# A change to a kernel

A Trainium2 kernel in raw Bass. Each change is traced through the code before it is run; then its result is given, and at the end why.

## The inputs

From the reference program:

~~~python
D_MODEL = 1024
BATCH = 1
SEQ = 512
DEPTH = 1
CHUNK = 64
Q_BLOCK = 128
EPS = 1e-6
NEG_INF = -1e30
MLA_HEADS = 8
MLA_Q_RANK = 384
MLA_KV_RANK = 256
MLA_NOPE_DIM = 64
MLA_ROPE_DIM = 32
MLA_V_DIM = 64
ROPE_BASE = 10000.0
SWA_Q_HEADS = 16
SWA_KV_HEADS = 2
SWA_GROUP = SWA_Q_HEADS // SWA_KV_HEADS
SWA_HEAD_DIM = 64
SWA_WINDOW = 128
SWA_WINDOW_CHUNKS = SWA_WINDOW // CHUNK
REL_BUCKETS = 32
REL_MAX_DIST = 128
D_FF = 2816
N_BRANCHES = 2
IN_SIZES = (MLA_Q_RANK, MLA_KV_RANK, MLA_ROPE_DIM,
            SWA_Q_HEADS * SWA_HEAD_DIM, SWA_KV_HEADS * SWA_HEAD_DIM, SWA_KV_HEADS * SWA_HEAD_DIM)
D_IN = sum(IN_SIZES)
IN_SPLIT_POINTS = tuple(int(s) for s in np.cumsum(IN_SIZES)[:-1])
MLA_OUT = MLA_HEADS * MLA_V_DIM
SWA_OUT = SWA_Q_HEADS * SWA_HEAD_DIM
kernel_name = "chunk_causal_hybrid_mla_swa_block"
_drawn_inputs = setup_inputs
def setup_inputs(seed: int = 0) -> dict:
    key = jax.random.key(seed)
    ks = jax.random.split(key, 24)
    def dense(k, fan_in, fan_out):
        return jax.random.normal(k, (DEPTH, fan_in, fan_out), jnp.float32) * fan_in ** -0.5
    def gain(k, dim):
        return 1.0 + 0.01 * jax.random.normal(k, (DEPTH, dim), jnp.float32)
    return {
        "x": jax.random.normal(ks[0], (BATCH, SEQ, D_MODEL), jnp.float32),
        "ffn1_norm": gain(ks[1], D_MODEL),
        "ffn1_w1": dense(ks[2], D_MODEL, D_FF),
        "ffn1_w3": dense(ks[3], D_MODEL, D_FF),
        "ffn1_w2": dense(ks[4], D_FF, D_MODEL),
        "mix_norm": gain(ks[5], D_MODEL),
        "w_in": dense(ks[6], D_MODEL, D_IN),
        "mla_q_norm": gain(ks[7], MLA_Q_RANK),
        "mla_w_uq": dense(ks[8], MLA_Q_RANK, MLA_HEADS * (MLA_NOPE_DIM + MLA_ROPE_DIM)),
        "mla_kv_norm": gain(ks[9], MLA_KV_RANK),
        "mla_w_ukv": dense(ks[10], MLA_KV_RANK, MLA_HEADS * (MLA_NOPE_DIM + MLA_V_DIM)),
        "rel_table": 0.5 * jax.random.normal(ks[11], (REL_BUCKETS, SWA_Q_HEADS), jnp.float32),
        "swa_sinks": 0.5 * jax.random.normal(ks[12], (DEPTH, SWA_Q_HEADS), jnp.float32),
        "w_gate": dense(ks[13], D_MODEL, N_BRANCHES * D_MODEL),
        "w_o_mla": dense(ks[14], MLA_OUT, D_MODEL),
        "w_o_swa": dense(ks[15], SWA_OUT, D_MODEL),
        "w_out": dense(ks[16], D_MODEL, D_MODEL),
        "ffn2_norm": gain(ks[17], D_MODEL),
        "ffn2_w1": dense(ks[18], D_MODEL, D_FF),
        "ffn2_w3": dense(ks[19], D_MODEL, D_FF),
        "ffn2_w2": dense(ks[20], D_FF, D_MODEL),
        "final_norm": 1.0 + 0.01 * jax.random.normal(ks[21], (D_MODEL,), jnp.float32),
    }
def setup_inputs(seed=0):
    import zlib
    import numpy as np
    out = dict(_drawn_inputs(seed))
    spreads = {}
    factors = {'ffn1_norm': 8.0,
     'mix_norm': 8.0,
     'mla_q_norm': 22.916,
     'mla_kv_norm': 25.453,
     'swa_sinks': 8.0,
     'ffn2_norm': 47.033,
     'final_norm': 30.078,
     'rel_table': 3.924}
    for name, (base, spread) in spreads.items():
        noise = np.random.default_rng([zlib.crc32(name.encode()), seed]).standard_normal(out[name].shape)
        drawn = base * np.exp(spread * noise) if base else spread * noise
        out[name] = __import__('jax').numpy.asarray(drawn.astype(out[name].dtype))
    for name, factor in factors.items():
        out[name] = (out[name] * factor).astype(out[name].dtype)
    return out
~~~

## The kernel

This version passes the check below. Parts that the changes do not touch are left out, as marked.

~~~python
import concourse.bass as bass
from concourse import mybir
from contextlib import ExitStack
import numpy as np
D, S, FF = 1024, 512, 2816
P = 128
KD = D // P
EPS = 1e-6
CHUNK = 64
NC = S // CHUNK
TT = S // P
NEG = -1e30
QR, KVR, ROPE, NOPE, VD = 384, 256, 32, 64, 64
MH = 8
SH, SKV, SD = 16, 2, 64
SG = SH // SKV
BUCKETS, MAX_DIST = 32, 128
BAND = 2 * CHUNK
NDIST = BAND + CHUNK - 1
PARTS = (8, 8, 6)
UNIT = 8 * P
LINE = 4 * S
STAGED, SPLIT = 4, 2
U_KS, U_VS, U_QS, U_LAT, U_KPE, U_UK, U_UV, U_UQ, U_GATE, U_OA, U_OB, U_OUT, U_MIX = (
    0, 1, 2, 10, 15, 16, 17, 18, 21, 37, 41, 49, 57)
G_QS, G_LAT, G_SUM, G_SPREAD, G_KPE, G_UK, G_UV, G_UQ, G_GATE, G_OA, G_OB, G_OUT, G_MIX = (
    2, (10, 11, 12, 14, 16), {"kv": 13, "q": 18}, {"kv": 15, "q": 23}, 17, 19, 24, 28, 36, 52, 60, 68, 76)
FFN_UNITS = 2 * sum(PARTS) + KD * len(PARTS)
MIX_U = MIX_G = FFN_UNITS
FFN2_U, FFN2_G = MIX_U + U_MIX, MIX_G + G_MIX
UNITS = FFN2_U + FFN_UNITS
LAST_F = PARTS[-1]
# ... lines 33 to 38 stand in the diff
    def halves(kind, t):
        return [(kind, t, 0), (kind, t, 1)]
    pieces = (halves("latent", 0) + halves("latent", 1) + halves("latent", 2) + [("sum", 0, "kv")]
              + [("latent", 3, 0), ("root", 0, "kv"), ("latent", 3, 1), ("spread", 0, "kv"), ("latent", 4, 0),
                 ("round", 0, "kv"), ("latent", 4, 1), ("rest", 0, "kv")] + halves("kpe", 0)
              + [("sum", 0, "q"), ("uk", 0, 0), ("uk", 1, 0), ("root", 0, "q"), ("uk", 2, 0), ("uk", 3, 0),
# ... lines 45 to 47 left out
    for t in range(2 * KD - 1):
        later += halves("gate", t)
# ... lines 50 to 82 left out
def used_up(kind, t, part):
# ... lines 84 to 86 left out
    last = {"latent": part == 1, "kpe": part == 1, "uk": t == 3, "uv": t == 3, "gate": part == 1}.get(kind, False)
    return {"latent": U_LAT + t, "kpe": U_KPE, "uk": U_UK, "uv": U_UV, "gate": U_GATE + t}[kind] if last else None
def trunk_layer(nc, x_t, gains, ffn1_w1, ffn1_w3, ffn1_w2, ffn2_w1, ffn2_w3, ffn2_w2, w_in, w_kpe, w_uk,
# ... lines 90 to 93 left out
    bias_rows = nc.dram_tensor("bias_rows", [SH, CHUNK, NDIST], f32)
    with ExitStack() as ctx:
        def sb(name, shape, dt=f32, scope=ctx, align=32):
            return scope.enter_context(nc.sbuf_tensor(name, shape, dt, align_bytes=align))
        def sem(name):
            return ctx.enter_context(nc.semaphore(name))
        var, rstd, corr, minus_half = (sb(n, [P, TT]) for n in ("var", "rstd", "corr", "minus_half"))
        gain = sb("gain", [P, 4 * KD + 5, 1])
        sink = sb("sink", [P, 2, 4])
        smax, nmax, den, rden, sinkd = (sb(n, [P, 2, 4]) for n in ("smax", "nmax", "den", "rden", "sinkd"))
        idn = sb("idn", [P, P])
        one = sb("one", [P, P])
        xg_hi = sb("xg_hi", [P, KD, S], f32r, align=LINE)
        xg_lo = sb("xg_lo", [P, KD, S], f32r, align=LINE)
        w_hi = sb("w_hi", [P, SPLIT, UNIT], f32r, align=LINE)
        w_lo = sb("w_lo", [P, SPLIT, UNIT], f32r, align=LINE)
        x = sb("x", [P, KD, S])
        staged = sb("staged", [P, STAGED, UNIT])
        rms = sb("rms", [P, S])
        acc = sb("acc", [P, 2, S])
        sq = sb("sq", [P, 2, S])
        diag = sb("diag", [P, TT, P])
        rope_sb = sb("rope_sb", [P, S])
        bias = sb("bias", [P, SG // 2, SKV, BAND])
        with ExitStack() as ffn:
            h_hi = sb("h_hi", [P, max(PARTS), S], f32r, ffn, align=LINE)
            h_lo = sb("h_lo", [P, max(PARTS), S], f32r, ffn, align=LINE)
            a_rms = sb("a_rms", [P, 2, S], f32, ffn)
            silu = sb("silu", [P, 2, S], f32, ffn)
            hid = sb("hid", [P, 2, S], f32, ffn)
            hot = sb("hot", [BUCKETS, NDIST], f32, ffn)
            rel = sb("rel", [BUCKETS, SH], f32, ffn)
            rel_rows = sb("rel_rows", [SH, NDIST], f32, ffn)
            end_hi = sb("end_hi", [P, KD, LAST_F * P], f32r, ffn, align=LINE)
            end_lo = sb("end_lo", [P, KD, LAST_F * P], f32r, ffn, align=LINE)
# ... lines 129 to 148 left out
        mask_sb = sb("mask_sb", [P, P])
# ... lines 150 to 152 left out
        bank = [ctx.enter_context(nc.psum_tensor(f"bank{b}", [P, S], f32)) for b in range(8)]
        O_BANK, S_BANK, T_BANK, RMS_BANK, SUM_BANK = 2, 4, 6, 6, 7
        def filler_bank(r):
            return bank[(3, 0, 1)[(r - G_LAT[0]) % 3]]
        staged_in = [sem(f"staged_in{n}") for n in range(STAGED)]
        hi_done, lo_done = sem("hi_done"), sem("lo_done")
        grp_ready = sem("grp_ready")
        grp_read = sem("grp_read")
# ... lines 161 to 167 stand in the diff
            sem("ss_ready"), sem("var_step"), sem("var_ready"), sem("root_ready"))
        rstd_step, diag_ready = sem("rstd_step"), sem("diag_ready")
        rms_banked, rms_ready = sem("rms_banked"), sem("rms_ready")
        tanh_done, silu_step, h_hi_done, h_ready = sem("tanh_done"), sem("silu_step"), sem("h_hi_done"), sem("h_ready")
        rel_banked, rel_copied, rows_out, bias_in = sem("rel_banked"), sem("rel_copied"), sem("rows_out"), sem("bias_in")
        lat_hi_done, lat_ready = sem("lat_hi_done"), sem("lat_ready")
        kpe_step, kpe_ready, ks_clear = sem("kpe_step"), sem("kpe_ready"), sem("ks_clear")
        vband_banked, vband_ready = sem("vband_banked"), sem("vband_ready")
        s_ready, s_step, max_ready, exp_done = sem("s_ready"), sem("s_step"), sem("max_ready"), sem("exp_done")
        den_step, swa_rden = sem("den_step"), sem("swa_rden")
        swa_probs, mla_probs = sem("swa_probs"), sem("mla_probs")
        t_ready, t_read, pv_done, o_read = sem("t_ready"), sem("t_read"), sem("pv_done"), sem("o_read")
        swa_hi_done, swa_ready = sem("swa_hi_done"), sem("swa_ready")
        om_hi_done, om_ready = sem("om_hi_done"), sem("om_ready")
        gate_tanh = sem("gate_tanh")
        sum_made, sum_hi_done, sum_ready = sem("sum_made"), sem("sum_hi_done"), sem("sum_ready")
        end_hi_done, end_lo_done = sem("end_hi_done"), sem("end_lo_done")
        end_ready, end_read, end_sq, end_acc, end_clear = (
            sem("end_ready"), sem("end_read"), sem("end_sq"), sem("end_acc"), sem("end_clear"))
        end_summed, end_var, end_root, end_step, end_diag, end_spread, end_rms = (
            sem("end_summed"), sem("end_var"), sem("end_root"), sem("end_step"), sem("end_diag"),
            sem("end_spread"), sem("end_rms"))
        out_scaled, dve_made, pool_made, out_sent = (
            sem("out_scaled"), sem("dve_made"), sem("pool_made"), sem("out_sent"))
        NORM_TILES = (KD, KD, KVR // P, QR // P, KD)
        NORM_X1, NORM_MIX, NORM_KV, NORM_Q, NORM_X2 = range(5)
# ... lines 194 to 198 left out
        LATENT = {"kv": (NORM_KV, (0, 1)), "q": (NORM_Q, (2, 3, 4))}
# ... lines 200 to 202 left out
        END_SUM, END_RMS = (7, 5), (6, 4)
        END_COLS = TT // HALVES
        M_SCALE = float(NOPE + ROPE) ** -0.5
        FFNS = ((0, 0, 0, ffn1_w1, ffn1_w3, ffn1_w2), (FFN2_U, FFN2_G, sum(PARTS), ffn2_w1, ffn2_w3, ffn2_w2))
        def loop(eng, n, body, first=0, last=0):
            for i in range(first):
                body(i)
            if n - last - first == 1:
                body(first)
            elif n - last > first:
                with eng.Fori(first, n - last) as i:
                    body(i)
            for i in range(n - last, n):
                body(i)
        def wait_past(eng, semaphore, value):
            if not isinstance(value, int) or value > 0:
                eng.wait_ge(semaphore, value)
        def half_cols(half):
            return slice(half * HALF, (half + 1) * HALF)
        def norm_rows(t):
            return slice(t * P, (t + 1) * P)
        def query_keys(i):
            return (i + 1) * P
        def m_step(n):
# ... lines 227 to 257 stand in the diff
                            load(w2[4 * i + j, :, f0 * P:(f0 + nf) * P], ub + j, i)
# ... lines 259 to 266 stand in the diff
                for pair in range(SG // 2):
                    src = bass.AP(bias_rows, (2 * pair + half) * CHUNK * NDIST + CHUNK - 1,
                                  [[NDIST - 1, CHUNK], [SG * CHUNK * NDIST, SKV], [1, BAND]])
                    sp.dma_start(bias[half * CHUNK:(half + 1) * CHUNK, pair], src).then_inc(bias_in, 16)
            u = MIX_U
            for t in range(2):
                load(w_in[5 + t], u + U_KS + t)
            def tiles_of(w, first_unit):
                def body(i):
                    for j in range(4):
                        load(w[4 * i + j], MIX_U + first_unit + j, i)
# ... lines 278 to 291 left out
            for half in range(HALVES):
                made = ((dve_made, 3, 0, 3), (pool_made, 2, 6, 8), (dve_made, 6, 3, 6))
                for semaphore, count, first, end in made:
                    sp.wait_ge(semaphore, count + (len(DVE_OUT) if semaphore is dve_made else len(POOL_OUT)) * half)
# ... lines 296 to 299 left out
        def _(pool):
# ... lines 301 to 304 left out
            def add_square(n, t, i=0):
                s = sq_base[n] + t
                pool.wait_ge(acc_clear, n + 1)
                pool.wait_ge(sq_done, s + 1 + 4 * i)
                wait_past(pool, acc_done, s + 4 * i)
                pool.tensor_tensor(acc[:, n % 2, :], acc[:, n % 2, :], sq[:, s % 2, :], ALU.add)\
                    .then_inc(acc_done, 1)
            def root(n):
                if n in (NORM_KV, NORM_Q):
                    pool.wait_ge(grp_read, summed_at[n][1])
                else:
                    pool.wait_ge(var_ready, spread_at[n])
                pool.wait_ge(half_ready, 1)
                pool.tensor_tensor(rstd[:, :], var[:, :], minus_half[:, :], ALU.pow).then_inc(root_ready, 1)
            def ffn_program(fb, n, of, bring=None):
# ... lines 320 to 322 left out
                for p, nf in enumerate(PARTS):
# ... lines 324 to 329 left out
                    loop(pool, nf // 2, hidden_lo)
                    fb += nf
                    if p == 0 and bring:
                        bring()
                if n is not None:
                    clear_acc(n)
                    loop(pool, 2, lambda i: [add_square(n, t, i) for t in range(4)], first=1)
            def send_bias_rows():
                pool.wait_ge(rel_copied, 1)
                src = rel_rows[:, :].unsqueeze(1).to_broadcast([SH, CHUNK, NDIST])
# ... lines 340 to 347 stand in the diff
            for n in (NORM_KV, NORM_Q):
                clear_acc(n)
            root(NORM_MIX)
            own = [root_ready, NORM_MIX + 1]
            def alone(semaphore, value):
                pool.wait_ge(*own)
                own[:] = [semaphore, value]
            def normalise(n):
                alone(swa_probs, n + 1)
                pool.wait_ge(swa_rden, n + 1)
                tiles = probs[:, n % 2, :].rearrange("p (t k) -> p t k", t=4)
                pool.tensor_tensor(tiles, tiles, rden[:, n % 2, :].unsqueeze(2).to_broadcast([P, 4, P]), ALU.mult)\
                    .then_inc(swa_probs, 1)
            def filler(kind, t, part):
                rope_rows = slice(NOPE, NOPE + ROPE)
                if kind == "latent" and part == 1:
                    n, first = (NORM_KV, 0) if t < 2 else (NORM_Q, 2)
# ... lines 365 to 383 left out
            def summed_lo(i):
                for j in range(4):
                    pool.wait_ge(sum_hi_done, j + 1 + 4 * i)
                    pool.tensor_tensor(summed[:, 4 * i + j, 1, :], gsum[:, j % 2, :],
                                       summed[:, 4 * i + j, 0, :].bitcast(f32), ALU.subtract).then_inc(sum_ready, 1)
# ... lines 389 to 400 left out
            def root_end(half):
                cols = slice(half * END_COLS, (half + 1) * END_COLS)
                pool.wait_ge(end_var, 2 * half + 2)
                pool.tensor_tensor(rstd[:, cols], var[:, cols], minus_half[:, cols], ALU.pow).then_inc(end_root, 1)
            def make_out(half):
                pool.wait_ge(out_scaled, KD * (half + 1))
                pool.wait_ge(end_rms, half + 1)
                for k in POOL_OUT:
                    pool.tensor_tensor(x[:, k, half_cols(half)], x[:, k, half_cols(half)], rms[:, half_cols(half)],
                                       ALU.mult).then_inc(pool_made, 1)
            add_end(0, range(KD - 1))
            root_end(0)
            add_end(1, range(5))
            make_out(0)
            add_end(1, range(5, KD - 1))
            root_end(1)
# ... lines 417 to 436 stand in the diff
                nc.scalar.activation(sq[:, s % 2, :], src, ACT.Square).then_inc(sq_done, 1)
            def square_free(n, t, i=0):
                wait_past(act, acc_done, sq_base[n] + t - 1 + 4 * i)
            def scale_hi(layer, t, i=0):
                k = 4 * i + t
                nc.scalar.activation(xg_hi[:, k, :], x[:, k, :], ACT.Copy,
                                     scale=gain[:, layer * KD + k, :]).then_inc(xg_hi_done, 1)
            def up_tile(u, g, f, j, i):
                split_hi(u + SPLIT, i)
                act.wait_ge(grp_read, g + 1 + 4 * i)
                nc.scalar.activation(silu[:, j, :], a_rms[:, j, :], ACT.Tanh, scale=0.5).then_inc(tanh_done, 1)
                split_hi(u + 1 + SPLIT, i)
                act.wait_ge(grp_read, g + 2 + 4 * i)
                nc.scalar.activation(h_hi[:, 2 * i + j, :], hid[:, j, :], ACT.Copy).then_inc(h_hi_done, 1)
            def end_split(k):
                u = LAST_U + k
                act.wait_ge(staged_in[u % STAGED], 16 * (u // STAGED + 1))
                nc.scalar.activation(end_hi[:, k, :], staged[:, u % STAGED, 0:LAST_F * P], ACT.Copy)\
                    .then_inc(end_hi_done, 1)
            def down_tiles(u, g, n, layer, i):
                for j in range(4):
                    split_hi(u + j + SPLIT, i)
                    if n is None:
                        continue
                    square_free(n, j, i)
                    act.wait_ge(grp_read, g + j + 1 + 4 * i)
                    if layer is not None:
                        scale_hi(layer, j, i)
                    square(n, x[:, 4 * i + j, :], j, i)
            def ffn_program(u, g, fb, n, layer):
                for p, nf in enumerate(PARTS):
                    def up(i):
# ... lines 469 to 475 stand in the diff
                            nc.scalar.activation(silu[:, j, :], a_rms[:, j, :], ACT.Tanh, scale=0.5)\
                                .then_inc(tanh_done, 1)
                            if j == 1:
                                split_hi(u + 3 + SPLIT)
                            act.wait_ge(grp_read, g + 2 * j + 2)
                            nc.scalar.activation(h_hi[:, j, :], hid[:, j, :], ACT.Copy).then_inc(h_hi_done, 1)
                        with act.Fori(1, nf // 2) as i:
                            up(i)
                    else:
                        loop(act, nf // 2, up, last=1 if u + 2 * nf == LAST_U else 0)
                    u, g, fb = u + 2 * nf, g + 2 * nf, fb + nf
                    if u == LAST_U:
                        return
# ... lines 489 to 511 stand in the diff
                b = bank[S_BANK + n % 2]
                act.wait_ge(max_ready, n + 1)
                if n >= 2:
                    act.wait_ge(t_ready, n - 1)
                if n < W_STEPS:
# ... lines 517 to 525 left out
            def read_transposed(n):
                cols = S if n < W_STEPS else query_keys(m_step(n)[1])
# ... lines 528 to 532 left out
            def read_output(n):
                if n < W_STEPS and n % 2 == 1:
                    act.wait_ge(pv_done, n + 1)
                    nc.scalar.activation(qs[:, :, n // 2, :, :],
                                         bank[O_BANK][:, :].rearrange("p (a b c) -> p a b c", a=4, b=2),
                                         ACT.Copy).then_inc(o_read, 1)
                elif n in PAIR_END:
                    pair = PAIR_END[n]
# ... lines 541 to 548 left out
            def filler(kind, t, part):
                if kind == "latent" and part == 1:
                    n, first = (NORM_KV, 0) if t < 2 else (NORM_Q, 2)
# ... lines 552 to 645 left out
        def _(dve):
# ... lines 647 to 650 left out
            def split_lo(u, i=0):
                if isinstance(i, int) and u + 4 * i >= LAST_U:
                    end_split(u + 4 * i - LAST_U)
                    return
                dve.wait_ge(hi_done, u + 1 + 4 * i)
                nc.vector.tensor_tensor(w_lo[:, u % SPLIT, :], staged[:, u % STAGED, :],
                                        w_hi[:, u % SPLIT, :].bitcast(f32), ALU.subtract).then_inc(lo_done, 1)
            def scale_lo(layer, t, i=0):
                k = 4 * i + t
                dve.wait_ge(xg_hi_done, KD * layer + t + 1 + 4 * i)
                nc.vector.scalar_tensor_tensor(out=xg_lo[:, k, :], in0=x[:, k, :],
                                               scalar=gain[:, layer * KD + k, :],
                                               in1=xg_hi[:, k, :].bitcast(f32), op0=ALU.mult, op1=ALU.subtract)\
                    .then_inc(xg_ready, 1)
            def variance(n, b, signal):
                dve.wait_ge(*summed_at[n])
                nc.vector.tensor_scalar(var[:, :], b[:, 0:TT], 1.0 / norm_width[n], EPS, ALU.mult, ALU.add)\
                    .then_inc(signal, 1)
            def rstd_columns(n):
                step = 3 * n
                def done(ins):
                    nonlocal step
                    ins.then_inc(rstd_step, 1)
                    step += 1
                    dve.wait_ge(rstd_step, step)
                dve.wait_ge(root_ready, n + 1)
                if n == 0:
                    dve.wait_ge(table_in, 1)
                done(nc.vector.tensor_tensor(corr[:, :], rstd[:, :], rstd[:, :], ALU.mult))
                done(nc.vector.scalar_tensor_tensor(out=corr[:, :], in0=corr[:, :], scalar=-0.5, in1=var[:, :],
                                                    op0=ALU.mult, op1=ALU.mult))
                done(nc.vector.scalar_tensor_tensor(out=rstd[:, :], in0=corr[:, :], scalar=1.5, in1=rstd[:, :],
                                                    op0=ALU.add, op1=ALU.mult))
                nc.vector.tensor_tensor(diag[:, :, :], idn[:, :].unsqueeze(1).to_broadcast([P, TT, P]),
                                        rstd[:, :].unsqueeze(2).to_broadcast([P, TT, P]), ALU.mult)\
                    .then_inc(diag_ready, 1)
            def read_rms(n):
                dve.wait_ge(rms_banked, spread_at[n])
                nc.vector.tensor_copy(rms[:, :], bank[RMS_BANK][:, :]).then_inc(rms_ready, 1)
                dve.wait_ge(rms_ready, spread_at[n])
            def read_a(g, j, i):
                dve.wait_ge(grp_ready, g + 1 + 4 * i)
                nc.vector.tensor_tensor(a_rms[:, j, :], bank[g % 4][:, :], rms[:, :], ALU.mult).then_inc(grp_read, 1)
            def finish_silu(f, j, i):
                dve.wait_ge(tanh_done, f + 1 + 2 * i)
                nc.vector.scalar_tensor_tensor(out=silu[:, j, :], in0=silu[:, j, :], scalar=1.0, in1=a_rms[:, j, :],
                                               op0=ALU.add, op1=ALU.mult).then_inc(silu_step, 1)
                dve.wait_ge(silu_step, 2 * f + 1 + 4 * i)
                nc.vector.tensor_tensor(silu[:, j, :], silu[:, j, :], rms[:, :], ALU.mult).then_inc(silu_step, 1)
            def read_b(g, f, j, i):
                dve.wait_ge(grp_ready, g + 1 + 4 * i)
                dve.wait_ge(silu_step, 2 * f + 2 + 4 * i)
                wait_past(dve, h_ready, f - 1 + 2 * i)
                nc.vector.tensor_tensor(hid[:, j, :], bank[g % 4][:, :], silu[:, j, :], ALU.mult).then_inc(grp_read, 1)
# ... lines 705 to 710 left out
            def down_tiles(u, g, factor, layer, i):
                for j in range(4):
                    k = 4 * i + j
                    dve.wait_ge(grp_ready, g + j + 1 + 4 * i)
                    nc.vector.scalar_tensor_tensor(out=x[:, k, :], in0=bank[(g + j) % 4][:, :], scalar=factor,
                                                   in1=x[:, k, :], op0=ALU.mult, op1=ALU.add).then_inc(grp_read, 1)
                    split_lo(u + j + SPLIT, i)
                    if layer is not None:
                        scale_lo(layer, j, i)
            def ffn_program(u, g, fb, layer, n, bring=None):
                for p, nf in enumerate(PARTS):
                    def up(i):
# ... lines 723 to 735 stand in the diff
                            finish_silu(fb + j, j, 0)
                            read_b(g + 2 * j + 1, fb + j, j, 0)
                        split_lo(u + 3 + SPLIT)
                        with dve.Fori(1, nf // 2) as i:
                            up(i)
                    else:
                        loop(dve, nf // 2, up, last=1 if u + 2 * nf == LAST_U else 0)
                    u, g, fb = u + 2 * nf, g + 2 * nf, fb + nf
                    if u == LAST_U:
                        return
# ... lines 746 to 767 stand in the diff
            def scores(n):
                b = bank[S_BANK + n % 2]
                def done(ins):
                    ins.then_inc(s_step, 1)
                    steps[0] += 1
                    dve.wait_ge(s_step, steps[0])
# ... lines 774 to 776 left out
                if n < W_STEPS:
                    c, half = n // 2, n % 2
                    tiles = b[:, :].rearrange("p (t k) -> p t k", t=4)
# ... lines 780 to 819 left out
            def filler(kind, t, part):
# ... lines 821 to 830 left out
                elif kind == "spread":
                    n, tiles = LATENT[part]
# ... lines 833 to 961 left out
            def variance_end(half):
                cols, base, step = end_columns(half), END_COLS * half, 3 * half
# ... lines 964 to 991 left out
            for half in range(HALVES):
                for k in range(KD):
# ... lines 994 to 997 left out
                    nc.vector.scalar_tensor_tensor(out=x[:, k, half_cols(half)], in0=bank[(LAST_G + n) % 4][:, 0:HALF],
                                                   scalar=0.25, in1=x[:, k, half_cols(half)],
                                                   op0=ALU.mult, op1=ALU.add).then_inc(end_read, 1)
# ... lines 1001 to 1007 left out
        def _(pe):
            def three(o, w_cols, u, hi, lo, start, stop):
                wh, wl = w_hi[:, u % SPLIT, w_cols], w_lo[:, u % SPLIT, w_cols]
                nc.tensor.matmul(o, wh, hi, start=start, stop=False)
                nc.tensor.matmul(o, wh, lo, start=False, stop=False)
                return nc.tensor.matmul(o, wl, hi, start=False, stop=stop)
            def unit_ready(u, i=0):
                pe.wait_ge(lo_done, u + 1 + 4 * i)
            def bank_free(g, i=0):
                wait_past(pe, grp_read, g - 3 + 4 * i)
                return bank[g % 4]
            def product(u, g, src, nk, i=0, arrive=None):
                unit_ready(u, i)
                o = bank_free(g, i)[:, :]
                for k in range(nk):
                    if arrive:
                        pe.wait_ge(arrive[0], arrive[1] + k + 1)
                    last = three(o, slice(k * P, (k + 1) * P), u, *src(k), k == 0, k == nk - 1)
                last.then_inc(grp_ready, 1)
            def pair_product(u, g, src, nk, i=0, arrive=None):
# ... lines 1028 to 1040 stand in the diff
                            last = three(bank[(g + j) % 4][:, :], slice(k * P, (k + 1) * P), u + j, *src(k),
                                         k == 0, k == nk - 1)
                        if half == 1:
                            last.then_inc(grp_ready, 1)
            def from_x(k):
                return xg_hi[:, k, :], xg_lo[:, k, :]
            def from_hidden(k):
# ... lines 1048 to 1053 stand in the diff
                                            start=True, stop=True)
                last.then_inc(signal, 1)
            def spread_rms(n, b=None, signal=None):
                b, signal = (bank[RMS_BANK], rms_banked) if b is None else (b, signal)
                pe.wait_ge(diag_ready, n + 1)
                nc.tensor.matmul(b[:, :], one[:, :], diag[:, :, :].rearrange("p a b -> p (a b)"),
                                 start=True, stop=True).then_inc(signal, 1)
            def ffn_program(u, g, fb, layer, n, bring=None):
                for p, nf in enumerate(PARTS):
# ... lines 1063 to 1072 stand in the diff
                        product(u + 3, g + 3, from_x, KD)
                        with pe.Fori(1, nf // 2) as i:
                            up(i)
                    else:
                        loop(pe, nf // 2, up)
                    u, g = u + 2 * nf, g + 2 * nf
                    if u == LAST_U:
                        return
                    def down(i):
                        for j in range(4):
                            product(u + j, g + j, from_hidden, nf, i, arrive=(h_ready, fb) if j == 0 else None)
                    loop(pe, KD // 4, down)
                    u, g, fb = u + KD, g + KD, fb + nf
            def relative_bias():
# ... lines 1087 to 1093 stand in the diff
                b = bank[S_BANK + n % 2]
                if n < 2:
                    pe.wait_ge(vband_ready, 2)
                    pe.wait_ge(grp_read, g + G_QS + 4 * (n + 1))
                else:
                    pe.wait_ge(exp_done, n - 1)
                if n < W_STEPS:
                    c, half = n // 2, n % 2
                    for j in range(2):
                        pair = 2 * half + j
                        last = nc.tensor.matmul(b[:, j * 2 * BAND:(j + 1) * 2 * BAND],
                                                qs[:, pair, c, :, :].rearrange("p a b -> p (a b)"),
                                                ks[:, :, c * CHUNK:c * CHUNK + BAND], start=True, stop=True)
                    last.then_inc(s_ready, 1)
# ... lines 1108 to 1116 left out
            for w in range(U_QS, U_LAT):
# ... lines 1118 to 1120 left out
                if w == 3:
                    pe.wait_ge(grp_read, g + U_VS + 1)
                    pe.wait_ge(rel_copied, 1)
                    for c in range(NC):
                        last = nc.tensor.transpose(bank[S_BANK + c // 4][:, (c % 4) * P:(c % 4 + 1) * P],
# ... lines 1126 to 1129 left out
            def transposes(n):
# ... lines 1131 to 1137 left out
                for t in range(4 if n < W_STEPS else m_step(n)[1] + 1):
                    to = (t % 2) * 2 + t // 2 if n < W_STEPS else t
                    last = nc.tensor.transpose(b[:, to * P:(to + 1) * P], probs[:, n % 2, t * P:(t + 1) * P], idn[:, :])
                last.then_inc(t_ready, 1)
            def swa_values(n):
# ... lines 1143 to 1146 left out
                for h in range(SKV):
                    rows = slice(h * SD, (h + 1) * SD)
                    last = nc.tensor.matmul(bank[O_BANK][rows, half * 2 * P:(half + 1) * 2 * P], vband[:, n // 2, rows],
# ... lines 1150 to 1171 left out
            def half_product(uu, r, half):
# ... lines 1173 to 1175 left out
                for k in range(4 * half, 4 * half + 4):
                    last = three(filler_bank(r)[:, :], slice(k * P, (k + 1) * P), uu, *from_x(k), k == 0, k == KD - 1)
                if half == 1:
                    last.then_inc(grp_ready, 1)
            def filler(kind, t, part):
# ... lines 1181 to 1190 left out
                elif kind == "uk":
# ... lines 1192 to 1194 left out
                    for k in range(2):
                        last = three(o, slice((2 * t + k) * P, (2 * t + k + 1) * P), u + U_UK, *latent(k),
                                     k == 0, k == 1)
                    last.then_inc(grp_ready, 1)
                elif kind == "uv":
# ... lines 1200 to 1202 left out
                    for k in range(2):
# ... lines 1204 to 1207 left out
                        last = nc.tensor.matmul(o, cl, vh, start=False, stop=k == 1)
                    last.then_inc(grp_ready, 1)
                elif kind == "uq":
                    o = next_bank(G_UQ + t)[:, :]
                    pe.wait_ge(lat_ready, 5)
                    for k in range(3):
                        tile = 3 * t + k
                        unit_ready(u + U_UQ + tile // 8)
                        last = three(o, slice((tile % 8) * P, (tile % 8 + 1) * P), u + U_UQ + tile // 8,
# ... lines 1217 to 1237 left out
            for d in range(KD):
# ... lines 1239 to 1243 left out
                for k in range(4):
                    tile = d % 2 * 4 + k
                    last = three(o, slice(tile * P, (tile + 1) * P), uu, om[:, 0, k, :], om[:, 1, k, :], k == 0, k == 3)
# ... lines 1247 to 1260 left out
            def end_product(half, k):
# ... lines 1262 to 1268 left out
                for f in range(LAST_F):
# ... lines 1270 to 1272 left out
                    hi, lo = h_hi[:, f, half_cols(half)], h_lo[:, f, half_cols(half)]
                    nc.tensor.matmul(o, end_hi[:, k, w_cols], hi, start=f == 0, stop=False)
                    nc.tensor.matmul(o, end_hi[:, k, w_cols], lo, start=False, stop=False)
                    last = nc.tensor.matmul(o, end_lo[:, k, w_cols], hi, start=False, stop=f == LAST_F - 1)
                last.then_inc(end_ready, 1)
            def sum_end(half):
                pe.wait_ge(end_acc, (KD - 1) * (half + 1))
                for t in range(END_COLS):
                    last = nc.tensor.matmul(bank[END_SUM[half]][:, t:t + 1], acc_end[:, half, norm_rows(t)], one[:, 0:1],
# ... lines 1282 to 1311 left out
    onehot = (np.arange(BUCKETS)[:, None] == buckets()[None, :]).astype(np.float32)
# ... lines 1313 to 1315 left out
    rope = np.concatenate([np.ones((NOPE, S)), cos, cos, -sin, sin]).astype(np.float32)
    mask = np.zeros((P, P), np.float32)
    mask[:CHUNK, CHUNK:] = NEG
    return dict(ident=np.eye(P, dtype=np.float32), ones=np.ones((P, P), np.float32), onehot=onehot, rope=rope, mask=mask)
# ... lines 1320 to 1344 left out
    gains = np.concatenate([columns(a[k].reshape(-1)) for k in
                            ("ffn1_norm", "mix_norm", "ffn2_norm", "final_norm", "mla_kv_norm", "mla_q_norm")], axis=1)
    head = np.arange(SH).reshape(SKV, 2, 2, 2).transpose(3, 1, 2, 0).reshape(2, 2, 4)
    sinks = np.repeat(a["swa_sinks"][0][head], CHUNK, axis=0)
# ... lines 1349 to 1352 left out
    out.update(w_in=tiles(big), w_kpe=kpe.reshape(KD, P, P).transpose(1, 0, 2).reshape(P, -1),
               w_uk=uk.transpose(1, 0, 2).reshape(P, -1), w_uv=uv.reshape(P, -1), w_uq=uq.reshape(3, P, UNIT),
               w_gate=gate.reshape(16, P, D), w_oa=oa.reshape(4, P, UNIT), w_ob=tiles(ob), w_out=tiles(a["w_out"][0]),
               rel_table=a["rel_table"], sinks=sinks)
# ... lines 1357 to 1372 left out
~~~

## The check

Each version is built for the chip and then run in the instruction-level simulator with its race detector on. The run must end, and the outputs must be finite and agree with the reference within bounds. A version can fail by a data race, a semaphore race, a deadlock, NaN or inf, wrong values, a read of memory that it has not written, or a refusal by the build. The simulator fills memory that was never written with NaN and refuses most reads of bytes that still belong to an earlier tile.

## Change 1, to the kernel above

~~~diff
--- before.py
+++ after.py
@@ -33,6 +33,8 @@
 LAST_U, LAST_G = UNITS - KD, FFN2_G + FFN_UNITS - KD
 HALVES, HALF = 2, S // 2
 AHEAD = 4
+FIRST = ((0, 2), (2, 4), (4, 8))
+WARM, WARM_COLS = 4, 256
 W_STEPS, M_STEPS = NC * 2, MH * TT
 STEPS = W_STEPS + M_STEPS
 def fillers():
@@ -161,7 +163,8 @@
         x_in = [sem(f"x_in{n}") for n in range(KD)]
         gain_in, const_in, rel_in, half_ready, table_in = (
             sem("gain_in"), sem("const_in"), sem("rel_in"), sem("half_ready"), sem("table_in"))
-        first_in, first_hi, first_lo = sem("first_in"), sem("first_hi"), sem("first_lo")
+        first_in = [sem(f"first_in{n}") for n in range(4)]
+        first_hi, first_lo, zero_made, early_in = sem("first_hi"), sem("first_lo"), sem("zero_made"), sem("early_in")
         xg_hi_done, xg_ready = sem("xg_hi_done"), sem("xg_ready")
         sq_done, acc_done, acc_clear = sem("sq_done"), sem("acc_done"), sem("acc_clear")
         ss_ready, var_step, var_ready, root_ready = (
@@ -227,31 +230,35 @@
             m = n - W_STEPS
             return m // (2 * TT) * 2 + m % 2, m // 2 % TT
         PAIR_END = {W_STEPS + 2 * TT * (pair + 1) - 1: pair for pair in range(MH // 2)}
+        first_whi, first_wlo = (v[:, :, :].rearrange("p a b -> p (a b)") for v in (end_hi, end_lo))
+        first_sq = [v[:, n, :] for v in (sq, a_rms, silu, hid) for n in range(2)]
+        def first_cols(n):
+            return slice(FIRST[n][0] * P, FIRST[n][1] * P)
+        def first_split(u, n):
+            return slice(u * UNIT + FIRST[n][0] * P, u * UNIT + FIRST[n][1] * P)
+        def first_load(eng, u, n):
+            signal = staged_in[u] if n == 2 else first_in[2 * n + u]
+            eng.dma_start(staged[:, u, first_cols(n)], (ffn1_w1, ffn1_w3)[u][0][:, first_cols(n)]).then_inc(signal, 16)
         block = ctx.enter_context(nc.Block())
         @block.sync
         def _(sp):
             def load(src, u, i=0):
                 wait_past(sp, lo_done, u - STAGED + 1 + 4 * i)
                 cols = int(np.prod(src.shape[1:]))
-                begin = UNIT // 2 if isinstance(i, int) and u + i == 0 else 0
-                sp.dma_start(staged[:, u % STAGED, begin:cols], src[:, begin:cols]).then_inc(staged_in[u % STAGED], 16)
+                sp.dma_start(staged[:, u % STAGED, 0:cols], src).then_inc(staged_in[u % STAGED], 16)
             def ffn_loads(ub, w1, w3, w2):
                 f0 = 0
                 for nf in PARTS:
                     def up(i):
                         for j in range(2):
                             load(w1[f0 + 2 * i + j], ub + 2 * j, i)
-                            if isinstance(i, int) and ub + i == 0 and j == 0:
-                                for k in range(1, KD // 2):
-                                    sp.dma_start(x[:, k, :], x_t[:, k, :]).then_inc(x_in[k], 16)
                             load(w3[f0 + 2 * i + j], ub + 2 * j + 1, i)
-                            if isinstance(i, int) and ub + i == 0 and j == 0:
-                                for k in range(KD // 2, KD):
-                                    sp.dma_start(x[:, k, :], x_t[:, k, :]).then_inc(x_in[k], 16)
-                                for to, of in ((one, ones), (idn, ident), (rope_sb, rope), (mask_sb, mask),
-                                               (sink, sinks)):
-                                    sp.dma_start(to.ap(), of).then_inc(const_in, 16)
-                    loop(sp, nf // 2, up, first=1 if ub == 0 else 0)
+                    if ub == 0:
+                        first_loads()
+                        with sp.Fori(1, nf // 2) as i:
+                            up(i)
+                    else:
+                        loop(sp, nf // 2, up)
                     ub += 2 * nf
                     def down(i):
                         for j in range(4):
@@ -259,8 +266,27 @@
                     loop(sp, KD // 4, down)
                     ub += KD
                     f0 += nf
-            sp.dma_start(staged[:, 0, 0:UNIT // 2], ffn1_w1[0, :, 0:UNIT // 2]).then_inc(first_in, 16)
-            sp.dma_start(x[:, 0, :], x_t[:, 0, :]).then_inc(x_in[0], 16)
+            def first_loads():
+                def x_tiles(*tiles):
+                    for k in tiles:
+                        sp.dma_start(x[:, k, :], x_t[:, k, :]).then_inc(x_in[k], 16)
+                first_load(sp, 0, 0)
+                x_tiles(0, 1)
+                first_load(sp, 0, 1)
+                x_tiles(2, 3)
+                first_load(sp, 1, 1)
+                first_load(sp, 0, 2)
+                x_tiles(4, 5)
+                first_load(sp, 1, 2)
+                x_tiles(6, 7)
+                load(ffn1_w1[1], 2)
+                for to, of in ((one, ones), (idn, ident)):
+                    sp.dma_start(to.ap(), of).then_inc(early_in, 16)
+                load(ffn1_w3[1], 3)
+                for to, of in ((hot, onehot), (rel, rel_table)):
+                    sp.dma_start(to.ap(), of).then_inc(rel_in, 16)
+                for to, of in ((rope_sb, rope), (mask_sb, mask), (sink, sinks)):
+                    sp.dma_start(to.ap(), of).then_inc(const_in, 16)
             ffn_loads(0, ffn1_w1, ffn1_w3, ffn1_w2)
             sp.wait_ge(rows_out, 16)
             for half in range(2):
@@ -340,8 +366,6 @@
                 pool.dma_start(bias_rows.ap(), src).then_inc(rows_out, 16)
             pool.memset(minus_half[:, :], -0.5).then_inc(half_ready, 1)
             clear_acc(NORM_X1)
-            for t in range(KD):
-                add_square(NORM_X1, t)
             ffn_program(0, NORM_MIX, NORM_X1, send_bias_rows)
             pool.wait_ge(grp_ready, MIX_G)
             pool.memset(ks[:, :, :], 0.0).then_inc(ks_clear, 1)
@@ -417,20 +441,17 @@
             make_out(1)
         @block.scalar
         def _(act):
+            act.dma_start(gain[:, :, 0], gains).then_inc(gain_in, 16)
+            first_load(act, 1, 0)
             act.wait_ge(half_ready, 1)
             nc.scalar.activation(corr[:, :], minus_half[:, :], ACT.Copy).then_inc(table_in, 1)
-            act.dma_start(gain[:, :, 0], gains).then_inc(gain_in, 16)
-            act.dma_start(hot[:, :], onehot).then_inc(rel_in, 16)
-            act.dma_start(rel[:, :], rel_table).then_inc(rel_in, 16)
             def split_hi(u, i=0):
                 if isinstance(i, int) and u + 4 * i >= LAST_U:
                     end_split(u + 4 * i - LAST_U)
                     return
                 act.wait_ge(staged_in[u % STAGED], 16 * (u // STAGED + 1) + 16 * i)
-                if u >= SPLIT:
+                if not (isinstance(i, int) and u + 4 * i < 2 * SPLIT):
                     act.wait_ge(grp_ready, groups_by(u - SPLIT) + 4 * i)
-                else:
-                    wait_past(act, grp_ready, u - SPLIT + 1 + 4 * i)
                 nc.scalar.activation(w_hi[:, u % SPLIT, :], staged[:, u % STAGED, :], ACT.Copy).then_inc(hi_done, 1)
             def square(n, src, t, i=0):
                 s = sq_base[n] + t
@@ -469,7 +490,7 @@
                         up_tile(u, g, fb, 0, i)
                         up_tile(u + 2, g + 2, fb + 1, 1, i)
                     if p == 0:
-                        for j in range(3):
+                        for j in range(0 if u else 2, 3):
                             split_hi(u + j + SPLIT)
                         for j in range(2):
                             act.wait_ge(grp_read, g + 2 * j + 1)
@@ -489,23 +510,30 @@
                     end = p == len(PARTS) - 1
                     loop(act, 2, lambda i: down_tiles(u, g, n if end else None, layer, i))
                     u, g = u + KD, g + KD
-            halves = slice(0, UNIT // 2), slice(UNIT // 2, UNIT)
-            act.wait_ge(first_in, 16)
-            nc.scalar.activation(w_hi[:, 0, halves[0]], staged[:, 0, halves[0]], ACT.Copy).then_inc(first_hi, 1)
+            def first_piece_hi(u, n):
+                act.wait_ge(staged_in[u] if n == 2 else first_in[2 * n + u], 16)
+                nc.scalar.activation(first_whi[:, first_split(u, n)], staged[:, u, first_cols(n)], ACT.Copy)\
+                    .then_inc(hi_done if n == 2 else first_hi, 1)
+            def first_x_hi(*tiles):
+                for k in tiles:
+                    act.wait_ge(x_in[k], 16)
+                    scale_hi(0, k)
+            first_piece_hi(0, 0)
             act.wait_ge(gain_in, 16)
+            first_x_hi(0)
+            first_piece_hi(1, 0)
+            first_x_hi(1)
+            first_piece_hi(0, 1)
+            first_x_hi(2, 3)
+            first_piece_hi(1, 1)
+            first_piece_hi(0, 2)
+            first_x_hi(4, 5)
+            first_piece_hi(1, 2)
+            first_x_hi(6, 7)
+            split_hi(2)
             for k in range(KD):
-                act.wait_ge(x_in[k], 16)
-                scale_hi(0, k)
-                if k == 0:
-                    act.wait_ge(staged_in[0], 16)
-                    nc.scalar.activation(w_hi[:, 0, halves[1]], staged[:, 0, halves[1]], ACT.Copy).then_inc(hi_done, 1)
-                if k == 3:
-                    split_hi(1)
-                if k >= 1:
-                    square_free(NORM_X1, k - 1)
-                    square(NORM_X1, x[:, k - 1, :], k - 1)
-            square_free(NORM_X1, KD - 1)
-            square(NORM_X1, x[:, KD - 1, :], KD - 1)
+                nc.scalar.activation(first_sq[k], x[:, k, :], ACT.Square).then_inc(sq_done, 1)
+            split_hi(3)
             ffn_program(0, 0, 0, NORM_MIX, 1)
             u, g = MIX_U, MIX_G
             def exponentials(n):
@@ -723,13 +751,15 @@
                         up_tile(u, g, fb, 0, i)
                         up_tile(u + 2, g + 2, fb + 1, 1, i)
                     if p == 0:
-                        split_lo(u + SPLIT)
+                        if u:
+                            split_lo(u + SPLIT)
+                        variance(n, bank[SUM_BANK], var_ready)
+                        rstd_columns(n)
+                        if u:
+                            split_lo(u + 1 + SPLIT)
+                        read_rms(n)
                         if bring:
                             bring()
-                        variance(n, bank[SUM_BANK], var_ready)
-                        rstd_columns(n)
-                        split_lo(u + 1 + SPLIT)
-                        read_rms(n)
                         split_lo(u + 2 + SPLIT)
                         for j in range(2):
                             read_a(g + 2 * j, j, 0)
@@ -746,22 +776,45 @@
                     end = p == len(PARTS) - 1
                     loop(dve, 2, lambda i: down_tiles(u, g, 0.25, layer if end else None, i))
                     u, g = u + KD, g + KD
-            for cols, high, low in ((slice(0, UNIT // 2), first_hi, first_lo),
-                                    (slice(UNIT // 2, UNIT), hi_done, lo_done)):
-                dve.wait_ge(high, 1)
-                nc.vector.tensor_tensor(w_lo[:, 0, cols], staged[:, 0, cols], w_hi[:, 0, cols].bitcast(f32),
-                                        ALU.subtract).then_inc(low, 1)
-                if low is first_lo:
-                    dve.wait_ge(gain_in, 16)
-                    scale_lo(0, 0)
+            nc.vector.memset(rms[:, :], 0.0).then_inc(zero_made, 1)
+            def first_piece_lo(u, n):
+                if n == 2:
+                    dve.wait_ge(hi_done, u + 1)
+                else:
+                    dve.wait_ge(first_hi, 2 * n + u + 1)
+                cols = first_split(u, n)
+                nc.vector.tensor_tensor(first_wlo[:, cols], staged[:, u, first_cols(n)],
+                                        first_whi[:, cols].bitcast(f32), ALU.subtract)\
+                    .then_inc(lo_done if n == 2 else first_lo, 1)
+            first_piece_lo(0, 0)
+            dve.wait_ge(gain_in, 16)
+            scale_lo(0, 0)
+            first_piece_lo(1, 0)
+            scale_lo(0, 1)
+            first_piece_lo(0, 1)
+            scale_lo(0, 2)
+            scale_lo(0, 3)
+            first_piece_lo(1, 1)
+            first_piece_lo(0, 2)
+            scale_lo(0, 4)
+            scale_lo(0, 5)
+            first_piece_lo(1, 2)
+            scale_lo(0, 6)
+            scale_lo(0, 7)
+            split_lo(2)
+            dve.wait_ge(acc_clear, NORM_X1 + 1)
             for k in range(1, KD):
-                scale_lo(0, k)
-                if k == 3:
-                    split_lo(1)
+                dve.wait_ge(sq_done, k + 1)
+                if k > 1:
+                    dve.wait_ge(acc_done, k)
+                nc.vector.tensor_tensor(acc[:, 0, :], first_sq[0] if k == 1 else acc[:, 0, :], first_sq[k], ALU.add)\
+                    .then_inc(acc_done, 2 if k == 1 else 1)
+            split_lo(3)
+            dve.wait_ge(early_in, 16 * 2)
             def relative_bias():
                 dve.wait_ge(rel_banked, 1)
                 nc.vector.tensor_copy(rel_rows[:, :], bank[S_BANK][0:SH, 0:NDIST]).then_inc(rel_copied, 1)
-                dve.wait_ge(const_in, 16 * 5)
+                dve.wait_ge(const_in, 16 * 3)
             ffn_program(0, 0, 0, 1, NORM_X1, relative_bias)
             u, g = MIX_U, MIX_G
             steps = [0]
@@ -1028,13 +1081,8 @@
                 for half in range(2):
                     for j in range(2):
                         if half == 0:
-                            if u + j == 0:
-                                pe.wait_ge(first_lo, 1)
-                            else:
-                                unit_ready(u + j, i)
+                            unit_ready(u + j, i)
                             bank_free(g + j, i)
-                        elif u + j == 0:
-                            unit_ready(u)
                         for k in range(half * nk // 2, (half + 1) * nk // 2):
                             if arrive and j == 0:
                                 pe.wait_ge(arrive[0], arrive[1] + k + 1)
@@ -1048,6 +1096,8 @@
                 return h_hi[:, k, :], h_lo[:, k, :]
             def sum_squares(n, b=None, signal=None):
                 b, signal = (bank[SUM_BANK], ss_ready) if b is None else (b, signal)
+                if n == NORM_X1:
+                    pe.wait_ge(early_in, 16 * 2)
                 pe.wait_ge(acc_done, sq_base[n + 1])
                 for t in range(TT):
                     last = nc.tensor.matmul(b[:, t:t + 1], acc[:, n % 2, norm_rows(t)], one[:, 0:1],
@@ -1063,10 +1113,15 @@
                     def up(i):
                         for j in range(4):
                             product(u + j, g + j, from_x, KD, i)
-                    if p == 0:
+                    if p == 0 and u == 0:
+                        first_pair()
+                        product_around(u + 2, g + 2, 6, lambda: sum_squares(n))
+                        product_around(u + 3, g + 3, 5, lambda: spread_rms(n))
+                        bring()
+                        with pe.Fori(1, nf // 2) as i:
+                            up(i)
+                    elif p == 0:
                         pair_product(u, g, from_x, KD, arrive=(xg_ready, KD * layer))
-                        if bring:
-                            bring()
                         sum_squares(n)
                         product(u + 2, g + 2, from_x, KD)
                         spread_rms(n)
@@ -1087,7 +1142,34 @@
                 pe.wait_ge(rel_in, 32)
                 nc.tensor.matmul(bank[S_BANK][0:SH, 0:NDIST], rel[:, :], hot[:, :], start=True, stop=True)\
                     .then_inc(rel_banked, 1)
-                pe.wait_ge(const_in, 16 * 5)
+            def first_pair():
+                for pair in range(KD // 2):
+                    for j in range(2):
+                        if pair < 2:
+                            pe.wait_ge(first_lo, 2 * pair + j + 1)
+                        elif pair == 2:
+                            unit_ready(j)
+                        for k in (2 * pair, 2 * pair + 1):
+                            if j == 0:
+                                pe.wait_ge(xg_ready, k + 1)
+                            cols = slice(j * UNIT + k * P, j * UNIT + (k + 1) * P)
+                            wh, wl, (hi, lo), o = first_whi[:, cols], first_wlo[:, cols], from_x(k), bank[j][:, :]
+                            nc.tensor.matmul(o, wh, hi, start=k == 0, stop=False)
+                            nc.tensor.matmul(o, wl, hi, start=False, stop=False)
+                            last = nc.tensor.matmul(o, wh, lo, start=False, stop=k == KD - 1)
+                        if pair == KD // 2 - 1:
+                            last.then_inc(grp_ready, 1)
+            def product_around(u, g, before, between):
+                unit_ready(u)
+                o = bank_free(g)[:, :]
+                for k in range(KD):
+                    if k == before:
+                        between()
+                    last = three(o, slice(k * P, (k + 1) * P), u, *from_x(k), k == 0, k == KD - 1)
+                last.then_inc(grp_ready, 1)
+            pe.wait_ge(zero_made, 1)
+            for n in range(WARM):
+                nc.tensor.matmul(bank[S_BANK + 1][:, 0:WARM_COLS], rms[:, 0:P], rms[:, 0:WARM_COLS], start=True, stop=True)
             ffn_program(0, 0, 0, 0, NORM_X1, relative_bias)
             u, g = MIX_U, MIX_G
             def scores(n):
~~~

### Trace

1. Hunks in order.
   - Constants: `FIRST`, `WARM`, `WARM_COLS`.
   - Semaphores: `first_in` becomes a list of four; `zero_made` and `early_in` are new.
   - Views: `first_whi`/`first_wlo` over `end_hi`/`end_lo`, `first_sq` over `sq, a_rms, silu, hid`, plus `first_load`.
   - SP: `load` loses `begin`; `first_loads` feeds staged slots 0 to 3, `x`, and the constants on `early_in`, `rel_in`, `const_in`.
   - Pool: the eight `add_square(NORM_X1, t)` calls go.
   - ACT: DMA order, `split_hi` condition, one shortened range, new opening.
   - DVE: `bring` moves later; new opening with sums into `acc[:, 0]`; `const_in` target 48.
   - PE: `pair_product` simplified, new wait in `sum_squares`, `first_pair`, `product_around`, warm matmuls into bank 5.

2. Loads. `first_load(u, n)` signals `first_in[2n+u]` for n=0,1 and `staged_in[u]` for n=2: indices 0, 1 (from ACT), 2, 3, one DMA each, each waited at 16. Pieces cover tiles 0-1, 2-3, 4-7, so all 1024 columns arrive. Units 2 and 3 use `load(ffn1_w1[1], 2)` and `load(ffn1_w3[1], 3)`, matching `w1[f0+2*i+j]` at `ub+2*j` with i=0, j=1. Their `lo_done` targets are -1 and 0, so neither waits. `Fori(1, 4)` then loads unit 4 at `lo_done` >= 1.

3. Can unit 4 overwrite slot 0 early? `lo_done`=1 comes from `first_piece_lo(0, 2)`, which follows DVE's (0,0) and (0,1); each waited for the matching ACT copy. The VectorE queue is strict FIFO in the Trainium skill's PSUM page. Unit 5 needs 2, from (1,2). Both slots are covered.

4. Piece counts. ACT issues (0,0), (1,0), (0,1), (1,1): `first_hi` 1, 2, 3, 4. DVE waits `2*n+u+1`: 1, 2, 3, 4. `hi_done` reaches 1 by (0,2), 2 by (1,2), 3 by `split_hi(2)`, 4 by `split_hi(3)`; DVE waits 1, 2, 3, 4 the same way. PE waits `first_lo` 2*pair+j+1 = 1, 2, 3, 4, then `unit_ready(j)` for 1 and 2 at pair 2; tiles 4-7, read in pairs 2 and 3, are exactly piece 2. Counts agree.

5. View bounds: `end_hi` has 8*768 = 6144 columns per partition; the views use 0 to 2047. `first_split(1, 2)` is 1536:2048, and PE's k=7, j=1 reads 1920:2048. Does another use of those bytes collide? `end_split` writes them at the kernel's end. Mix buffers written over them follow `grp_ready` events; the printed `ks` memset waits `grp_ready, MIX_G`. The mix declarations are left out, but PE's reads end by `grp_ready` 2, within the first pair.

6. `split_hi` without its PE wait for units 2 and 3: w_hi slots 0 and 1 have no earlier content now, since units 0 and 1 live in the end views. `split_hi(4)` fails the `< 2 * SPLIT` test and waits `groups_by(2)`, the group of unit 2. With symbolic i the callers pass u >= 2, which used the `groups_by` branch before too. ACT's range from 2 yields only `split_hi(4)`; DVE skips 2 and 3 and does `split_lo(4)`. No unit is split twice.

7. `xg`: ACT's `scale_hi` order is 0..7 with `x_in[k]` and `gain_in` waited. DVE waits `xg_hi_done` t+1 and writes in order; PE waits `xg_ready` k+1 at j=0, and j=1 reuses the same k.

8. Squares. ACT writes `first_sq[k]`, `sq_done` 1..8. DVE at k=1 waits `acc_clear` 1 and `sq_done` 2, adds [0]+[1], increments by 2. k=2 waits `acc_done` 2, gives 3; k=4 waits 4, gives 5; k=7 waits 7, gives 8. `sum_squares` waits `sq_base[1]` = 8, so the total matches the eight removed increments. Is an increment by 2 legal? The Trainium skill's overview says compute semaphores increment by 1. That reads as the usual value; no printed check refuses 2, so this stays a residual doubt.

9. Reuse of the square buffers. NORM_MIX's first `square` waits `acc_done` >= 7, while `sq[:, 0]` was last read at k=1 (value 2). Pool's first `add_square` waits 8 before incrementing, so DVE and Pool never increment `acc_done` concurrently. `silu` is rewritten by ACT after a `grp_read` that DVE signals past the adds; `a_rms` and `hid` are rewritten by DVE itself, behind waited adds.

10. Constants. `one` and `idn` are on `early_in`; PE waits 32 before its first use of `one` (the warm matmuls read `rms`), DVE waits 32 before `rstd_columns`. `spread_rms` follows on PE. `const_in` gets three DMAs and the DVE wait is 48. PE lost its wait: do `rope_sb`, `mask_sb` or `sink` reach PE unordered? DVE waits `const_in` before its first `grp_read`, and later PE groups wait on `grp_read`, so any PE use in the mixer is behind it. Other `const_in` waiters could only stand in left-out lines.

11. Deadlock walk. PE: `first_pair` (`grp_ready` 2), product 2 to k=5, then `sum_squares` needs `acc_done` 8. DVE reaches that after `split_lo(2)`, needing ACT's squares, none of which wait on PE. `split_lo(3)` needs `split_hi(3)`, likewise free. DVE `variance` gets the sums and Pool's root answers (call inside left-out lines, formerly behind the removed adds). `diag_ready` releases `spread_rms` at k=5 of product 3, DVE `read_rms` follows, then `relative_bias` waits `rel_banked`. PE signals it right after product 3, with no dependence on later DVE work. `split_lo(4)` needs `hi_done` 5: ACT needs `grp_ready` 3 and the unit 4 load. PE's trip i=1 needs `grp_read` >= 1 from `read_a` of bank 0. No cycle.

12. PSUM. Group 2 stays open in bank 2 while sums go to bank 7; group 3 in bank 3 while the spread goes to bank 6. `start=True` clears bits in its own 2 KiB bank only, per the Trainium skill's PSUM page. First-pair groups sit in banks 0 and 1, start only at k=0, and contain all three terms of the split.

13. Warm matmuls: `rms` is fully zeroed, `zero_made` waited, 256 columns into bank 5, never read. `read_rms` overwrites `rms` only after `rms_banked`, issued by PE after them; matmuls complete in program order. Later writers of bank 5 are PE first. Nothing is left open here.

14. For FFN2 (u nonzero), DVE keeps split, variance, columns, split, read; `bring` is None there. PE keeps `pair_product`, `sum_squares`, product, spread.

15. Weighing. No printed line gives a fault on any schedule. The riskiest new access is the shared use of `acc`/`sq`/`hid` as square storage with DVE incrementing `acc_done`; `dve.wait_ge(acc_done, k)` and the total of 8 close it. Residual risks are the increment by 2 and unseen waiters or mix buffers. The forecast is that the version passes.

Verdict before the run: it passes the check (chance of passing: 84 in 100).

### Result

The version passed the check. It also gave the right result on a Trainium2 chip.

## Why change 1 passed

A near version failed with a data race:

~~~text
RaceCondition: Single-core race (core 0)
WRITE(w_hi) without proper synchronization with prior op READ(w_hi) which is PE instruction #108, but this WRITE is only synchronized with PE instructions through #106.
Prior Instruction I-5217 :  PE Matmult out=[dt.float32@bank0_set:[[512, 128], [1, 512]]] in=[dt.float32r@xg_lo_set:[[4096, 128], [1, 512]], dt.float32r@w_hi_set:[[2048, 128], [1, 128]]] start_tensor_calc=False stop_tensor_calc=False tile_size=(128, 128) tile_position=(0, 0) 
[cut]
~~~

From that version to this one:

~~~diff
--- before.py
+++ after.py
@@ -451,5 +451,5 @@
                     return
                 act.wait_ge(staged_in[u % STAGED], 16 * (u // STAGED + 1) + 16 * i)
-                if u >= 2 * SPLIT:
+                if not (isinstance(i, int) and u + 4 * i < 2 * SPLIT):
                     act.wait_ge(grp_ready, groups_by(u - SPLIT) + 4 * i)
                 nc.scalar.activation(w_hi[:, u % SPLIT, :], staged[:, u % STAGED, :], ACT.Copy).then_inc(hi_done, 1)
~~~

The place most easily broken is dropping the PE wait in `split_hi`. Units 0 and 1 are now split into `first_whi`, so the copies of units 2 and 3 are the first writes of `w_hi` slots 0 and 1 and need no wait on PE. Inside the rolled loop, however, `up_tile(u, g, fb, 0, i)` with u = 0 calls `split_hi(u + SPLIT, i)`, and there u = 2 stands for unit 2 + 4*i, which is unit 6 at i = 1. It writes slot 0, which unit 4's product reads.

The line `if not (isinstance(i, int) and u + 4 * i < 2 * SPLIT)` exempts only literal units below 4, so a register `i` always waits on `groups_by(u - SPLIT) + 4 * i`.

The near version tested `u >= 2 * SPLIT`. For u = 2 or 3 with a register `i` that is false, and the wait vanished. Its message names a `w_hi` write unordered against a PE matmul of `w_hi` with `xg_lo` into bank 0. This is likely unit 4 (group 4, bank 0) overwritten by unit 6; the writer is not named. The kernel before had `if u >= SPLIT`, which covered u = 2 and 3.

The rule comes from code and message: the ACT write must wait for PE's last read of that slot.

The trace in hindsight. The forecast was right. Step 6 decided it: "With symbolic i the callers pass u >= 2, which used the `groups_by` branch before too", and the new test keeps that branch for them. Step 15 nevertheless named `acc_done` as the riskiest place, while the near version broke at the wait of step 6.

The results settle the doubt of step 8: an increment by 2 on `acc_done` was accepted by build and simulator, and the chip run gave the right result. The pass also leaves no fault from the unseen `const_in` waiters of step 10. Step 5 on the mix buffers, step 6 on the value of `groups_by`, and step 11 on Pool's `root` call rested partly on left-out lines.

To carry over. When a wait is dropped for the first few units of a ring, check every call that reaches the test with a loop register: the constant part alone, here u = 2 with `i` from 1, does not say which unit is meant, and the slot's earlier reader may need the wait.
